# Short-convolution input product moved from the Pool engine to the Vector engine in the odd layer, with the Pool's convolution steps and weight splits rescheduled

A Trainium2 kernel in raw Bass, reviewed for correctness before it was run.

## The reference

~~~python
import jax, jax.numpy as jnp
from jax import lax
import numpy as np
D_MODEL = 1024
BATCH = 1
SEQ = 1024
DEPTH = 2
DEC_BATCH = 1
DEC_SEQ = 32
PAST_LEN = 512
CHUNK = 64
Q_BLOCK = 128
D_HEAD = 64
H_A = (D_MODEL // 2) // D_HEAD
B_WIDTH = D_MODEL // 2
G_B = 4
B_CHUNK = 128
H_C = (D_MODEL // 2) // D_HEAD
KV_C = max(1, H_C // 4)
H_IDX = 4
D_IDX = 64
TOPK_MAX = 256
D_D = D_MODEL // 2
CONV_W = 3
D_FF = 4 * D_MODEL
N_EVEN = (DEPTH + 1) // 2
N_ODD = DEPTH // 2
EPS = 1e-6
NEG = -1e30
EVEN_SPLITS = (H_A * D_HEAD, H_A * D_HEAD, H_A * D_HEAD, B_WIDTH, B_WIDTH)
ODD_SPLITS = (H_C * D_HEAD, KV_C * D_HEAD, KV_C * D_HEAD, H_IDX * D_IDX, D_IDX, H_IDX, D_D, D_D, D_D)
EVEN_IN = sum(EVEN_SPLITS)
ODD_IN = sum(ODD_SPLITS)
MIX_OUT = H_A * D_HEAD + B_WIDTH
kernel_name = 'hybrid_streaming_encoder_step'
def rms_norm(x, g):
    xf = x.astype(jnp.float32)
    y = xf * lax.rsqrt(jnp.mean(xf * xf, axis=-1, keepdims=True) + EPS)
    return (y * g.astype(jnp.float32)).astype(x.dtype)
def split_cols(z, sizes):
    offs = np.cumsum((0,) + tuple(sizes))
    return [z[..., int(offs[i]):int(offs[i + 1])] for i in range(len(sizes))]
def to_blocks(a):
    b, s = a.shape[:2]
    return jnp.moveaxis(a.reshape((b, s // Q_BLOCK, Q_BLOCK) + a.shape[2:]), 1, 0)
def from_blocks(a):
    nb, b, qb = a.shape[:3]
    return jnp.moveaxis(a, 0, 1).reshape((b, nb * qb) + a.shape[3:])
def stick_breaking(q, k, v, q_pos, k_pos):
    f32 = jnp.float32
    z = jnp.einsum('bqhd,bkhd->bhqk', q.astype(f32), k.astype(f32)) * (D_HEAD ** -0.5)
    mask = k_pos[None, :] < q_pos[:, None]
    log_stay = jnp.where(mask, jax.nn.log_sigmoid(-z), 0.0)
    csum = jnp.cumsum(log_stay, axis=-1)
    after = csum[..., -1:] - csum
    w = jnp.where(mask, jnp.exp(jax.nn.log_sigmoid(z) + after), 0.0)
    return jnp.einsum('bhqk,bkhd->bqhd', w.astype(v.dtype), v)
def dsa_attend(q, qi, wi, q_pos, k, v, ki, k_pos, top_k):
    f32 = jnp.float32
    qk_idx = jnp.einsum('bqhe,bke->bqhk', qi.astype(f32), ki.astype(f32)) * (D_IDX ** -0.5)
    score = jnp.einsum('bqhk,bqh->bqk', jax.nn.relu(qk_idx), wi.astype(f32)) * (H_IDX ** -0.5)
    admissible = (k_pos[None, :] // CHUNK) <= (q_pos[:, None] // CHUNK)
    score = jnp.where(admissible, score, NEG)
    _, idx = lax.top_k(score, top_k)
    gather = jax.vmap(lambda rows, ii: rows[ii])
    k_sel = gather(k, idx)
    v_sel = gather(v, idx)
    sel_ok = (k_pos[idx] // CHUNK) <= (q_pos[None, :, None] // CHUNK)
    b_, nq = q.shape[:2]
    qg = q.reshape(b_, nq, KV_C, H_C // KV_C, D_HEAD)
    logits = jnp.einsum('bqgrd,bqkgd->bqgrk', qg.astype(f32), k_sel.astype(f32)) * (D_HEAD ** -0.5)
    logits = jnp.where(sel_ok[:, :, None, None, :], logits, NEG)
    p = jax.nn.softmax(logits, axis=-1)
    out = jnp.einsum('bqgrk,bqkgd->bqgrd', p.astype(v.dtype), v_sel)
    return out.reshape(b_, nq, H_C, D_HEAD)
def spatial_gate(u, vb, ws, bs, fresh_partial):
    pos = jnp.arange(B_CHUNK)
    causal = (pos[None, :] // CHUNK) <= (pos[:, None] // CHUNK)
    w = ws * causal.astype(ws.dtype)
    b_, t = vb.shape[:2]
    cg = B_WIDTH // G_B
    if fresh_partial:
        vr = vb.reshape(b_, 1, t, G_B, cg)
        w = w[:, :t, :t]
        bias = bs[:, :t]
    else:
        vr = vb.reshape(b_, t // B_CHUNK, B_CHUNK, G_B, cg)
        bias = bs
    mixed = jnp.einsum('gpq,bnqgc->bnpgc', w, vr) + bias.T[:, :, None]
    return u * mixed.reshape(b_, t, B_WIDTH)
def short_conv(cin, conv_w, prev):
    b_, t = cin.shape[:2]
    if prev is None:
        prev = jnp.zeros((b_, CONV_W - 1, D_D), cin.dtype)
    padded = jnp.concatenate([prev, cin], axis=1)
    y = conv_w[0] * padded[:, 0:t]
    for j in range(1, CONV_W):
        y = y + conv_w[j] * padded[:, j:j + t]
    return y, padded[:, t:]
def even_mixer(h, w_in, gq, gk, gb, ws, bs, w_out, past_k=None, past_v=None):
    b_, t = h.shape[:2]
    q, k, v, u, vb = split_cols(h @ w_in, EVEN_SPLITS)
    q = rms_norm(q.reshape(b_, t, H_A, D_HEAD), gq)
    k = rms_norm(k.reshape(b_, t, H_A, D_HEAD), gk)
    v = v.reshape(b_, t, H_A, D_HEAD)
    if past_k is None:
        pos = jnp.arange(t)
        att = from_blocks(lax.map(lambda a: stick_breaking(a[0], k, v, a[1], pos),
                                  (to_blocks(q), pos.reshape(-1, Q_BLOCK))))
    else:
        p = past_k.shape[1]
        att = stick_breaking(q, jnp.concatenate([past_k, k], axis=1),
                             jnp.concatenate([past_v, v], axis=1),
                             p + jnp.arange(t), jnp.arange(p + t))
    u = jax.nn.gelu(u)
    vb = rms_norm(jax.nn.gelu(vb), gb)
    gated = spatial_gate(u, vb, ws, bs, past_k is not None)
    out = jnp.concatenate([att.reshape(b_, t, -1), gated], axis=-1) @ w_out
    return out, k, v, vb
def odd_mixer(h, w_in, gq, gk, conv_w, w_out, past_k=None, past_v=None, past_ki=None, past_conv=None):
    b_, t = h.shape[:2]
    q, k, v, qi, ki, wi, gate_b, gate_c, hd = split_cols(h @ w_in, ODD_SPLITS)
    q = rms_norm(q.reshape(b_, t, H_C, D_HEAD), gq)
    k = rms_norm(k.reshape(b_, t, KV_C, D_HEAD), gk)
    v = v.reshape(b_, t, KV_C, D_HEAD)
    qi = qi.reshape(b_, t, H_IDX, D_IDX)
    if past_k is None:
        pos = jnp.arange(t)
        top_k = min(TOPK_MAX, t // 4)
        att = from_blocks(lax.map(lambda a: dsa_attend(a[0], a[1], a[2], a[3], k, v, ki, pos, top_k),
                                  (to_blocks(q), to_blocks(qi), to_blocks(wi), pos.reshape(-1, Q_BLOCK))))
    else:
        p = past_k.shape[1]
        top_k = min(TOPK_MAX, (p + t) // 4)
        att = dsa_attend(q, qi, wi, p + jnp.arange(t),
                         jnp.concatenate([past_k, k], axis=1),
                         jnp.concatenate([past_v, v], axis=1),
                         jnp.concatenate([past_ki, ki], axis=1),
                         jnp.arange(p + t), top_k)
    conv, new_conv = short_conv(gate_c * hd, conv_w, past_conv)
    out = jnp.concatenate([att.reshape(b_, t, -1), gate_b * conv], axis=-1) @ w_out
    return out, k, v, ki, new_conv
def sq_relu_ffn(h, w1, w2):
    return jnp.square(jax.nn.relu(h @ w1)) @ w2
def setup_inputs(seed: int = 0) -> dict:
    key = jax.random.key(seed)
    ks = iter(jax.random.split(key, 32))
    def nrm(shape, scale=1.0):
        return jax.random.normal(next(ks), shape, jnp.float32) * scale
    def gain(shape):
        return 1.0 + 0.05 * nrm(shape)
    return {
        'x_prompt': nrm((BATCH, SEQ, D_MODEL)),
        'x_sample': nrm((DEC_BATCH, DEC_SEQ, D_MODEL)),
        'cache_a_k': nrm((N_EVEN, DEC_BATCH, PAST_LEN, H_A, D_HEAD)),
        'cache_a_v': nrm((N_EVEN, DEC_BATCH, PAST_LEN, H_A, D_HEAD)),
        'cache_c_k': nrm((N_ODD, DEC_BATCH, PAST_LEN, KV_C, D_HEAD)),
        'cache_c_v': nrm((N_ODD, DEC_BATCH, PAST_LEN, KV_C, D_HEAD)),
        'cache_c_kidx': nrm((N_ODD, DEC_BATCH, PAST_LEN, D_IDX)),
        'state_d_conv': nrm((N_ODD, DEC_BATCH, CONV_W - 1, D_D)),
        'norm_mix_g': gain((DEPTH, D_MODEL)),
        'norm_ffn_g': gain((DEPTH, D_MODEL)),
        'w_in_even': nrm((N_EVEN, D_MODEL, EVEN_IN), D_MODEL ** -0.5),
        'gq_a': gain((N_EVEN, D_HEAD)),
        'gk_a': gain((N_EVEN, D_HEAD)),
        'g_b': gain((N_EVEN, B_WIDTH)),
        'ws_b': nrm((N_EVEN, G_B, B_CHUNK, B_CHUNK), B_CHUNK ** -0.5),
        'bs_b': gain((N_EVEN, G_B, B_CHUNK)),
        'w_out_even': nrm((N_EVEN, MIX_OUT, D_MODEL), MIX_OUT ** -0.5),
        'w_in_odd': nrm((N_ODD, D_MODEL, ODD_IN), D_MODEL ** -0.5),
        'gq_c': gain((N_ODD, D_HEAD)),
        'gk_c': gain((N_ODD, D_HEAD)),
        'conv_w_d': nrm((N_ODD, CONV_W, D_D), CONV_W ** -0.5),
        'w_out_odd': nrm((N_ODD, MIX_OUT, D_MODEL), MIX_OUT ** -0.5),
        'w_ffn1': nrm((DEPTH, D_MODEL, D_FF), D_MODEL ** -0.5),
        'w_ffn2': nrm((DEPTH, D_FF, D_MODEL), D_FF ** -0.5),
    }
def reference(x_prompt, x_sample, cache_a_k, cache_a_v, cache_c_k, cache_c_v, cache_c_kidx, state_d_conv,
              norm_mix_g, norm_ffn_g, w_in_even, gq_a, gk_a, g_b, ws_b, bs_b, w_out_even,
              w_in_odd, gq_c, gk_c, conv_w_d, w_out_odd, w_ffn1, w_ffn2):
    xp, xs = x_prompt, x_sample
    ak_p, av_p, ak_s, av_s, bv_s = [], [], [], [], []
    ck_p, cv_p, ci_p, ck_s, cv_s, ci_s, dc_p, dc_s = [], [], [], [], [], [], [], []
    for i in range(DEPTH):
        j = i // 2
        hp = rms_norm(xp, norm_mix_g[i])
        hs = rms_norm(xs, norm_mix_g[i])
        if i % 2 == 0:
            lw = (w_in_even[j], gq_a[j], gk_a[j], g_b[j], ws_b[j], bs_b[j], w_out_even[j])
            mp, kp, vp, _ = even_mixer(hp, *lw)
            ms, ks_, vs_, vbs = even_mixer(hs, *lw, past_k=cache_a_k[j], past_v=cache_a_v[j])
            ak_p.append(kp); av_p.append(vp)
            ak_s.append(ks_); av_s.append(vs_); bv_s.append(vbs)
        else:
            lw = (w_in_odd[j], gq_c[j], gk_c[j], conv_w_d[j], w_out_odd[j])
            mp, kp, vp, kip, cvp = odd_mixer(hp, *lw)
            ms, ks_, vs_, kis, cvs = odd_mixer(hs, *lw, past_k=cache_c_k[j], past_v=cache_c_v[j],
                                               past_ki=cache_c_kidx[j], past_conv=state_d_conv[j])
            ck_p.append(kp); cv_p.append(vp); ci_p.append(kip); dc_p.append(cvp)
            ck_s.append(ks_); cv_s.append(vs_); ci_s.append(kis); dc_s.append(cvs)
        xp = xp + mp
        xs = xs + ms
        xp = xp + sq_relu_ffn(rms_norm(xp, norm_ffn_g[i]), w_ffn1[i], w_ffn2[i])
        xs = xs + sq_relu_ffn(rms_norm(xs, norm_ffn_g[i]), w_ffn1[i], w_ffn2[i])
    return (xp, xs,
            jnp.stack(ak_p), jnp.stack(av_p), jnp.stack(ak_s), jnp.stack(av_s),
            jnp.stack(bv_s),
            jnp.stack(ck_p), jnp.stack(cv_p), jnp.stack(ci_p),
            jnp.stack(ck_s), jnp.stack(cv_s), jnp.stack(ci_s),
            jnp.stack(dc_p), jnp.stack(dc_s))
_drawn_inputs = setup_inputs
def setup_inputs(seed=0):
    import zlib
    import numpy as np
    out = dict(_drawn_inputs(seed))
    spreads = {}
    factors = {'gq_a': 4.208, 'gq_c': 8.0}
    for name, (base, spread) in spreads.items():
        noise = np.random.default_rng([zlib.crc32(name.encode()), seed]).standard_normal(out[name].shape)
        drawn = base * np.exp(spread * noise) if base else spread * noise
        out[name] = __import__('jax').numpy.asarray(drawn.astype(out[name].dtype))
    for name, factor in factors.items():
        out[name] = (out[name] * factor).astype(out[name].dtype)
    return out
~~~

## The kernel before

This version passed the check below.

Parts that the change does not touch are left out, as marked.

~~~python
from contextlib import ExitStack
import concourse.bass as bass
from concourse import mybir
F32 = mybir.dt.float32
F32R = mybir.dt.float32r
BF16 = mybir.dt.bfloat16
I32 = mybir.dt.int32
ALU = mybir.AluOpType
ACT = mybir.ActivationFunctionType
P = 128
D = 1024
KT = D // P
TP, TS = 1024, 32
NT = TP + TS
NTT = 9
NCH, CH = 3, NT // 3
FF = 4096
PAST = 512
PT = PAST // P
HD = 64
NH = 8
EPS = 1e-6
SPMAX = 20.0
NEG = -1e30
SC_UP = 2.0 ** 24
BIG = 2.0 ** 100
QC = 512
UN = 2048
EQ, EK, EV, EU, EVB = 0, 4, 8, 12, 16
OQ, OK, OV, OKI, OB, OC, OH = 0, 4, 5, 8, 9, 13, 17
NZ = 21
ODD_UNITS = [(1024, 68), (768, 256), (0, 256), (256, 256), (512, 256),
# ... lines 33 to 35 left out
J_EIN = 1
E_UNITS = [0, 2, 4, 7, 9, 11, 13, 16, 22, 25]
E_COLS = [2048, 2304, 1536, 1792, 0, 256, 512, 768, 1024, 1280]
E_SVB, E_SQ, E_RQ, E_SK, E_RK = 6, 15, 18, 24, 27
J_EOUT = J_EIN + 31
J_F0 = J_EOUT + 8
J_N2 = J_F0 + 160
J_OI = J_N2 + 1
J_OIN = J_OI + 3
J_OS = J_OIN + 12
J_OR = J_OIN + 18
J_OOUT = J_OIN + 24
J_F1 = J_OOUT + 8
NCHUNK = FF // 256
TOPK = 256
TOPK_S = (PAST + TS) // 4
SCORE0 = [0, 0, 0] + [sum(P * (b + 1) for b in range(2, n)) for n in range(3, 9)]
SC_S = sum(P * (b + 1) for b in range(2, 8))
def tok(i):
    return i * P, (P if i < 8 else TS)
def build_encoder(nc, dram):
    ctx = ExitStack()
    with ctx:
# ... lines 59 to 61 left out
        def sem(name):
            return ctx.enter_context(nc.semaphore(name))
        ZB = NT * 4
# ... lines 65 to 69 left out
        Z = at("Z", o_z, [P, NZ, NT])
# ... lines 71 to 91 left out
        G_MIX, G_FFN, G_QA, G_KA, G_VB, G_QC, G_KC, G_CW = 0, 16, 32, 33, 34, 38, 39, 40
# ... lines 93 to 116 left out
        PS = ctx.enter_context(nc.psum_tensor("PS", [P, 8, 512], F32))
# ... lines 118 to 122 left out
        spill = nc.dram_tensor("x_spill", [P, KT * NT], F32).ap()
# ... lines 124 to 156 left out
        class Chain:
# ... lines 158 to 169 left out
            def end(self, times):
                assert self.n == self.first + self.per
                self.n, self.loop = self.first + self.per * times, 0
        def evacuated(eng, j, dj2=0):
            eng.wait_ge(set_free[j % 2], j // 2 + 1 + dj2)
        def out_start(eng, dst, src, **kw):
            eng.dma_start(dst, src, **kw).then_inc(out_dma, 16)
            outs[0] += 1
        HB = [0, 8, 16, 24, 28, 36]
# ... lines 179 to 185 left out
        def gemm_tile(pe, j, slot, nk, wcol, wstep, m, rhs, dj2=0, blk=None, between=None):
# ... lines 187 to 189 left out
            for k in range(nk):
# ... lines 191 to 194 left out
                for n, (a, b) in enumerate(((0, 0), (0, 1), (1, 0))):
                    lhs = w_sp[:, slot, a, k * wstep + wcol:k * wstep + wcol + m]
                    for c in range(NCH):
                        mm = pe.matmul(out[0:m, c, :], lhs, rhs(k, b)[:, c * CH:(c + 1) * CH],
                                       start=(k == 0 and n == 0), stop=(k == nk - 1 and n == 2))
            mm.then_inc(job_done, 1)
        def ffn_h(k, b):
            return hz[:, k, b, :] if k < 6 else h[:, k - 6, b, :]
# ... lines 203 to 207 left out
        def pe_ffn(pe, u0, j0, blkh, c0, times):
# ... lines 209 to 214 left out
            pe.wait_ge(rt_done, 3 * times - 2)
            pe.matmul(PS[:, 6, 0:TS], ones[:, :], rstd[:, TP:NT], start=True, stop=True).then_inc(ss_done, 1)
            gemm_tile(pe, j0 + 1, u0 % 2, KT, P, 256, P, ffn_h)
            def chunk(c, first_up=True, du=0, dj2=0, dh=0):
# ... lines 219 to 250 left out
        def dve_ffn(dve, ch, j0, c0, times):
# ... lines 252 to 257 left out
            def up(c, dj2=0, dj=0, dt=0, last=True):
                j = j0 if c == 0 else j0 + 2 + 10 * (c - 1)
                for t in range(2):
                    dve.wait_ge(job_done, j + t + 1 + dj)
                    dve.scalar_tensor_tensor(tri3(rbuf[:, t, :]), psz(j + t), 0.0, tri3(rstd[:, :]), ALU.max,
                                             ALU.mult).then_inc(set_free[(j + t) % 2], 1)
                    if t == 0 or last:
                        low(c, t, dt)
            def down(c, dj2=0, dj=0, dt=0, low_of=None):
                j = j0 + 2 + 10 * c + (2 if c < 15 else 0)
                for m in range(KT):
                    dve.wait_ge(job_done, j + m + 1 + dj)
                    dve.tensor_tensor(tri3(xT[:, m, :]), psz(j + m), tri3(xT[:, m, :]),
                                      ALU.add).then_inc(set_free[(j + m) % 2], 1)
# ... lines 272 to 286 left out
        NBLK = [0, 2, 3, 5]
        NJOB = {0: J_N0, 2: J_N2}
        GAIN = [G_MIX, G_FFN, G_MIX + 8, G_FFN + 8]
        def act_pre_ffn(act, n):
            for k in range(KT):
# ... lines 292 to 298 left out
                if k == 6:
                    act.wait_ge(job_done, {1: J_F0, 3: J_F1}[n])
                g = GAIN[n] + k
                act.activation(ffn_h(k, 0), xT[:, k, :], ACT.Copy, scale=gv[:, g:g + 1]).then_inc(hi_done, 1)
        def dve_pre_ffn(dve, n, j0):
            dve.wait_ge(x_back, 16 * (n // 2 + 1))
            for k in range(KT):
                dve.wait_ge(job_done, j0 + k + 1)
                dve.tensor_tensor(tri3(xT[:, k, :]), psz(j0 + k), tri3(xT[:, k, :]),
                                  ALU.add).then_inc(set_free[(j0 + k) % 2], 1)
                g = GAIN[n] + k
                dve.wait_ge(hi_done, 8 * NBLK[n] + k + 1)
                dve.scalar_tensor_tensor(ffn_h(k, 1), xT[:, k, :], gv[:, g:g + 1], ffn_h(k, 0).bitcast(F32),
                                         ALU.mult, ALU.subtract).then_inc(h_ready, 1)
                dve.wait_ge(sq_done, 8 * (n - 1) + k + 1)
                if k >= 1:
# ... lines 315 to 320 left out
        def act_x_sums(act):
# ... lines 322 to 335 left out
            act.dma_start(spill, xT[:, :, :].rearrange("p k n -> p (k n)")).then_inc(spilled, 16)
            act.wait_ge(job_done, J_N0 + 1)
            act.activation(tri3(rstd[:, :]), psz(J_N0), ACT.Copy).then_inc(set_free[J_N0 % 2], 1)
        def dve_x_lo(dve, ch):
            for k in range(KT):
                dve.wait_ge(hi_done, k + 1)
                dve.scalar_tensor_tensor(h[:, k, 1, :], xT[:, k, :], gv[:, G_MIX + k:G_MIX + k + 1],
                                         h[:, k, 0, :].bitcast(F32), ALU.mult, ALU.subtract).then_inc(h_ready, 1)
                if k == 4:
                    dve_x_diag(dve, ch)
        def dve_x_diag(dve, ch):
            dve.wait_ge(xss_done, NTT + 1)
            ch.link(dve.reciprocal(xss[:, 0, :], xss[:, 1, :]))
            for i in range(NTT):
                dve.tensor_scalar(diag[:, i, :], ident[:, :], xss[:, 0, i:i + 1], None, ALU.mult).then_inc(xd_done, 1)
        def pe_x_spread(pe):
            pe.wait_ge(xd_done, NTT)
            d = diag[:, :, :].rearrange("p i n -> p (i n)")
            for c in range(NCH):
                mm = pe.matmul(psz(J_N0)[:, c, :], ones[:, :], d[:, c * CH:(c + 1) * CH], start=True, stop=True)
            mm.then_inc(job_done, 1)
        def act_norm(act, n):
            j = NJOB[n]
# ... lines 359 to 361 left out
            act.dma_start(spill, xT[:, :, :].rearrange("p k n -> p (k n)")).then_inc(spilled, 16)
            act.wait_ge(job_done, j + 1)
            act.activation(tri3(rstd[:, :]), psz(j), ACT.Sqrt, bias=eps[:, 0:1],
                           scale=1.0 / D).then_inc(set_free[j % 2], 1)
# ... lines 366 to 368 left out
        def pe_norm(pe, n):
            j = NJOB[n]
            pe.wait_ge(set_free[j % 2], j // 2)
            for k in range(KT):
                pe.wait_ge(sq_done, 8 * (n - 1) + k + 1)
                for c in range(NCH):
                    mm = pe.matmul(psz(j)[:, c, :], ones[:, :], sq[:, k, c * CH:(c + 1) * CH],
                                   start=(k == 0), stop=(k == KT - 1))
            mm.then_inc(job_done, 1)
        def dve_norm(dve, ch, n):
            evacuated(dve, NJOB[n])
# ... lines 380 to 382 left out
            for k in range(KT + 1):
                if k < KT:
                    if k >= 4:
                        tile_ready(dve, NBLK[n], k - 4)
                    dve.scalar_tensor_tensor(hnf[:, k % 4, :], xT[:, k, :], gv[:, g0 + k:g0 + k + 1], rstd[:, :],
                                             ALU.mult, ALU.mult).then_inc(hf_done, 1)
                if k % 2:
                    dve.wait_ge(hi_done, 8 * NBLK[n] + k)
# ... lines 391 to 421 left out
        def act_root(act, r, j, cnt):
            act.wait_ge(job_done, j + 1)
            act.activation(tri3(r[0:32 * cnt, :]), psz(j)[0:32 * cnt], ACT.Sqrt,
                           bias=eps[0:32 * cnt, 0:1]).then_inc(set_free[j % 2], 1)
        def pe_sums(pe, tiles, j, q0):
            pe.wait_ge(set_free[j % 2], j // 2)
            for t, x in enumerate(tiles):
                pe.wait_ge(zsq, q0 + t + 1)
                for c in range(NCH):
                    mm = pe.matmul(psz(j)[32 * t:32 * t + 32, c, :], heads[:, :], x[:, c * CH:(c + 1) * CH],
                                   start=True, stop=True)
            mm.then_inc(job_done, 1)
        def dve_spread4(dve, ch, x):
            ch.link(dve.memset(x[:, :, :], 0.0))
# ... lines 436 to 441 left out
        def pe_spread4(pe, x, r, j, group):
            pe.wait_ge(sp4, group)
            pe.wait_ge(zr, group + 1)
            for t in range(4):
                pe.wait_ge(set_free[(j + t) % 2], (j + t) // 2)
                for c in range(NCH):
                    mm = pe.matmul(psz(j + t)[:, c, :], x[:, t, :], r[:, c * CH:(c + 1) * CH], start=True, stop=True)
                mm.then_inc(job_done, 1)
        def pe_spread(pe, r, j, cnt, group):
            pe.wait_ge(zr, group + 1)
            for t in range(cnt):
                pe.wait_ge(set_free[(j + t) % 2], (j + t) // 2)
                for c in range(NCH):
                    mm = pe.matmul(psz(j + t)[:, c, :], spread[32 * t:32 * t + 32, :],
                                   r[32 * t:32 * t + 32, c * CH:(c + 1) * CH], start=True, stop=True)
                mm.then_inc(job_done, 1)
        def dve_recip(dve, r, j, cnt):
            evacuated(dve, j)
            dve.reciprocal(r[0:32 * cnt, :], r[0:32 * cnt, :]).then_inc(zr, 1)
        def dve_scale(dve, s0, g, j, cnt):
            for t in range(cnt):
                dve.wait_ge(job_done, j + t + 1)
                dve.scalar_tensor_tensor(tri3(Z[:, s0 + t, :]), tri3(Z[:, s0 + t, :]), gv[:, g:g + 1], psz(j + t),
                                         ALU.mult, ALU.mult).then_inc(set_free[(j + t) % 2], 1)
        vb_turned, vb_read = sem("vb_turned"), sem("vb_read")
        v_turned, v_read = sem("v_turned"), sem("v_read")
# ... lines 468 to 545 left out
        def dve_spatial(dve, items):
            dve.wait_ge(g_done, 8)
            for i in items:
# ... lines 549 to 556 left out
                u = Z[:, EU:EU + 4, c0:c0 + m]
                dve.tensor_tensor(u, x, u, ALU.mult).then_inc(sg_rd, 1)
        def pe_even_proj(pe):
            def unit(n, *between):
# ... lines 561 to 571 left out
            for t in range(4):
                pe.wait_ge(zsq, t + 1)
                for c in range(NCH):
                    mm = pe.matmul(psz(j)[:, c, :], ones[:, :], Z[:, EK + t, c * CH:(c + 1) * CH],
                                   start=(t == 0), stop=(t == 3))
            mm.then_inc(job_done, 1)
            unit(3)
            unit(4, lambda: pe_vb_turns(pe, range(0, 3)), lambda: pe_vb_turns(pe, range(3, 6)))
# ... lines 580 to 588 left out
        def act_even_proj(act):
# ... lines 590 to 598 left out
            j = J_EIN + E_SVB
            act.wait_ge(job_done, j + 1)
            act.activation(tri3(r_q), psz(j), ACT.Sqrt, bias=eps[:, 0:1], scale=1.0 / 512).then_inc(set_free[j % 2], 1)
            gelu(7, EU + 2)
# ... lines 603 to 611 left out
        def dve_even_proj(dve, ch):
# ... lines 613 to 615 left out
            def out(j, s):
                j += J_EIN
                dve.wait_ge(job_done, j + 1)
                dve.tensor_tensor(tri3(Z[:, s, :]), psz(j), tri3(rstd[:, :]), ALU.mult)\
                   .then_inc(set_free[j % 2], 1)
# ... lines 621 to 626 left out
            for t in range(4):
                dve.scalar_tensor_tensor(Z[:, EVB + t, :], Z[:, EVB + t, :], gv[:, G_VB + t:G_VB + t + 1],
                                         r_q, ALU.mult, ALU.mult).then_inc(zn, 1)
            out(7, EU + 2)
            out(8, EU + 3)
# ... lines 632 to 654 left out
        STEPS = [(p_, qc_, kt_) for p_ in range(4) for qc_ in range(2) for kt_ in range(4 * qc_ + 3, -1, -1)]
        NP = len(STEPS)
        STEPS += [(None, None, kt_) for kt_ in range(4, -1, -1)]
        NS = len(STEPS)
# ... lines 659 to 678 left out
        CT = [sum(not last(x) for x in range(s + 1)) for s in range(NS)]
# ... lines 680 to 774 left out
        def dve_stick(dve, ch):
# ... lines 776 to 780 left out
            for it in range(NS + 6):
                s = it - 3
                if 0 <= s < NS:
                    dve.wait_ge(a_s, s + 1)
                    z = cut(zs[s % 5], s)
                    dve.scalar_tensor_tensor(z, cut(PS[:, 4:6, :], s), -1.0, z, ALU.mult, ALU.add).then_inc(a_t, 1)
                if it < NS:
                    dve.wait_ge(a_z, 2 * it + 2)
# ... lines 789 to 825 left out
        def pool_stick(pool):
            for s in range(NS):
# ... lines 828 to 833 left out
                if s >= 3:
                    pool.wait_ge(a_s, s - 2)
                    pool.wait_ge(a_ct, CT[s - 3])
                pool.tensor_scalar(hi, x, 1.0, 1.0, ALU.mult, ALU.mult).then_inc(a_hi, 1)
                pool.wait_ge(a_hi, s + 1)
                pool.tensor_tensor(lo, x, hi.bitcast(F32), ALU.subtract).then_inc(a_lo, 1)
# ... lines 840 to 867 left out
        O_SQ = 16
# ... lines 869 to 876 left out
        NPAIR = 36
        BLOCKS = [0, 1, 2, 3, 4, 5, 6, 7, 8]
        ROWS = [P] * 6 + [TS]
        SC0 = [SCORE0[b] for b in range(2, 8)] + [SC_S]
        SCN = [P * (b + 1) for b in range(2, 8)] + [PAST + TS]
        ACT_BLOCKS, DVE_BLOCKS = (5, 4, 3), (2, 1, 6, 0)
        def banks(b, n, m):
            return PS[0:m, b:b + 2, :].rearrange("p b n -> p (b n)")[:, 0:n]
        def act_z_evac(act, j0, s0, n, func):
            Zf = Z[:, :, :].rearrange("p s n -> p (s n)")
            with act.Fori(0, n // 2) as i:
                for t in range(2):
                    act.wait_ge(job_done, j0 + t + 1 + i * 2)
                    dst = Zf[:, bass.ds(i * (2 * NT) + (s0 + t) * NT, NT)]
                    act.activation(tri3(dst), psz(j0 + t), func).then_inc(set_free[(j0 + t) % 2], 1)
        def pe_odd_sums(pe):
            pe.wait_ge(set_free[J_OS % 2], J_OS // 2)
            for t in (0, 4, 1, 2, 3):
                pe.wait_ge(zsq, 13 + t)
                g = 32 * (t % 4)
                for c in range(NCH):
                    mm = pe.matmul(psz(J_OS)[g:g + 32, c, :], (heads5 if t == 4 else heads)[:, :],
                                   Z[:, O_SQ + t, c * CH:(c + 1) * CH], start=(t != 4), stop=(t != 0))
            mm.then_inc(job_done, 1)
        def pe_odd_spread(pe):
            pe.wait_ge(sp4, 2)
            pe.wait_ge(zr, 3)
            for t in range(5):
                j = J_OR + t
                pe.wait_ge(set_free[j % 2], j // 2)
                for c in range(NCH):
                    mm = pe.matmul(psz(j)[:, c, :], spread5[:, t, :], r_o[:, c * CH:(c + 1) * CH], start=True, stop=True)
                mm.then_inc(job_done, 1)
        def pe_scores(pe):
            for n2 in range(14):
# ... lines 912 to 933 left out
        def pe_odd(pe):
            hh = lambda k, b: h[:, k, b, :]
            gemm_in_unit(pe, U_OIN, J_OI, widths=(68,), blk=3)
            pe.wait_ge(w_split, U_OIN + 2)
            gemm_tile(pe, J_OI + 1, (U_OIN + 1) % 2, KT, 0, 256, P, hh)
            evacuated(pe, J_OI)
# ... lines 940 to 961 left out
            gemm_in_unit(pe, U_OIN + 9, J_OIN + 15)
            pe.wait_ge(w_split, U_OIN + 11)
            gemm_tile(pe, J_OIN + 17, (U_OIN + 10) % 2, KT, 0, 256, P, hh)
            pe_odd_spread(pe)
# ... lines 966 to 1055 left out
        def act_odd(act, ch):
            act.wait_ge(job_done, J_OI + 1)
            act.activation(tri3(kiD[0:64, :]), psz(J_OI)[0:64], ACT.Copy)
            act.activation(tri3(Z[0:68, OKI, :]), psz(J_OI)[0:68], ACT.Copy).then_inc(set_free[J_OI % 2], 1)
            for t in range(2):
                j = J_OI + 1 + t
                act.wait_ge(job_done, j + 1)
                act.activation(tri3(qi[:, t, :]), psz(j), ACT.Copy).then_inc(set_free[j % 2], 1)
            for n in range(28):
# ... lines 1065 to 1079 left out
            for t in range(12):
                for _ in range(3):
                    if n < 32:
                        count(n)
                        n += 1
                act.wait_ge(job_done, J_OIN + t + 1)
                act.activation(tri3(Z[:, (OQ if t < 6 else OB - 6) + t, :]), psz(J_OIN + t),
                               ACT.Copy).then_inc(set_free[(J_OIN + t) % 2], 1)
# ... lines 1088 to 1091 left out
            for j, s in ((13, OB + 6), (14, OB + 7), (15, OB + 8), (16, OB + 9), (17, OB + 10), (23, OB + 11)):
                act.wait_ge(job_done, J_OIN + j + 1)
                act.activation(tri3(Z[:, s, :]), psz(J_OIN + j), ACT.Copy).then_inc(set_free[(J_OIN + j) % 2], 1)
            for n in range(3):
# ... lines 1096 to 1128 left out
        def dve_odd(dve, ch):
            dve.wait_ge(i_tp, 1)
            for i0, n, m, b in ((0, 7, P, 7), (7, 1, P, 6), (8, 1, TS, 6)):
                c = (i0 % 7) * 68
                src = PS[0:m, b, c:c + n * 68].rearrange("p (i d) -> p i d", d=68)
                dve.tensor_copy(kitok[0:m, i0:i0 + n, :], src[:, :, 0:HD]).then_inc(i_rd, 1)
                dve.tensor_scalar(wi[0:m, i0:i0 + n, :], src[:, :, HD:68], SC_UP * 4 ** -0.5, None, ALU.mult).then_inc(i_rd, 1)
            dve.wait_ge(i_tp, 2)
            dve.tensor_copy(kipT[:, :], PS[:, 6, :]).then_inc(i_rd, 1)
            dve.wait_ge(i_rd, 7)
            for n in range(28):
# ... lines 1140 to 1145 left out
                if hh == 0:
                    dve.tensor_scalar(s, x, w, None, ALU.mult).then_inc(i_acc, 1)
                else:
                    dve.wait_ge(i_acc, n)
                    dve.scalar_tensor_tensor(s, x, w, s, ALU.mult, ALU.add).then_inc(i_acc, 1)
                if hh == 3 and bi < 6:
                    dve.wait_ge(i_acc, n + 1)
                    ch.link(dve.memset(score[0:64, SC0[bi] + SCN[bi] - 64:SC0[bi] + SCN[bi]], NEG))
            CNT, KV, KEPT, THR, UP, LOW = range(2, 8)
# ... lines 1155 to 1216 left out
            ch.link(dve.tensor_tensor(u(KEPT), f(CNT), f(KV), ALU.is_ge))
            ch.link(dve.copy_predicated(u(THR), u(KEPT), u(UP)))
            LE = CNT
            for bi in range(7):
                m, n, k = ROWS[bi], SCN[bi], TOPK if bi < 6 else TOPK_S
                s = score[0:m, SC0[bi]:SC0[bi] + n]
                le, eq, rank = (sel[0:m, r, 0:n] for r in range(3))
                thr, room = bs_[0:m, THR, bi:bi + 1], bs_[0:m, LE, bi:bi + 1]
                ch.link(dve.tensor_scalar(le, s, thr, 0.0, ALU.is_le, ALU.add, accum_out=room))
                ch.mark(dve.tensor_scalar(room, room, k - n + 0.5, BIG, ALU.add, ALU.mult))
                ch.link(dve.tensor_scalar(eq, s, thr, BIG, ALU.is_equal, ALU.mult))
                ch.link(dve.tensor_tensor_scan(rank, eq, eq, 0.0, ALU.add, ALU.max))
                ch.link(dve.scalar_tensor_tensor(eq, rank, room, eq, ALU.is_le, ALU.mult))
                ch.link(dve.scalar_tensor_tensor(s, le, -BIG, eq, ALU.mult, ALU.add))
            dve_recip(dve, r_o, J_OS, 4)
            ch.link(dve.memset(spread5[:, :, :], 0.0))
            for t in range(4):
                r = slice(32 * t, 32 * t + 32)
                ch.mark(dve.tensor_copy(spread5[r, t, :], spread[r, :]))
            ch.sync()
            for rows, half, x in ((4, 1, 1.0), (3, 1, 0.0), (3, 0, 1.0)):
                ch.link(dve.memset(spread5[0:rows, 4, 64 * half:64 * half + 64], x))
            dve.memset(spread5[0:2, 4, 0:64], 0.0).then_inc(sp4, 1)
            dve_scale(dve, OQ, G_QC, J_OR, 4)
            dve_scale(dve, OK, G_KC, J_OR + 4, 1)
            for n in range(3):
                i = n * 3
                dve.wait_ge(c_tp, n + 1)
                if n < 2:
                    dve.tensor_copy(vtc[:, i:i + 3, :], PS[:, 4 + n, 0:3 * P].rearrange("p (i d) -> p i d", i=3)).then_inc(c_rd[0], 1)
                else:
                    dve.tensor_copy(vtc[:, 6:8, :], PS[:, 4 + n, 0:2 * P].rearrange("p (i d) -> p i d", i=2)).then_inc(c_rd[0], 1)
                    dve.tensor_copy(vtc[0:TS, 8, :], PS[0:TS, 4 + n, 2 * P:3 * P]).then_inc(c_rd[0], 1)
            ch.link(dve.memset(m01[:, :, :], 0.0))
            ch.mark(dve.memset(m01[0:64, 0, 64:128], NEG))
            ch.mark(dve.memset(m01[0:64, 1, 192:256], NEG))
            ch.sync()
            for it in range(NPAIR + 4):
                if 1 <= it <= NPAIR:
                    i = it - 1
                    m = P if i < 32 else TS
                    dve.wait_ge(c_e, 2 * i + 2)
                    dve.reciprocal(st[0:m, 2, 2 * i:2 * i + 2], st[0:m, 1, 2 * i:2 * i + 2]).then_inc(c_r, 1)
                if it < NPAIR:
                    b = BLOCKS[it // 4]
                    m, n = (P, (b + 1) * P) if b < 8 else (TS, PAST + TS)
                    mask = m01[:, b, 0:n] if b < 2 else score[0:m, SC0[b - 2]:SC0[b - 2] + n]
                    for e in range(2):
                        t = 2 * it + e
                        dve.wait_ge(c_l, t + 1)
                        if t >= 6:
                            dve.wait_ge(c_t, t - 5)
                        dve.tensor_tensor_reduce(Lb[0:m, t % 6, 0:n], banks(2 * e, n, m), mask, -HD ** -0.5, 3e38,
                                                 ALU.add, ALU.min, st[0:m, 0, t:t + 1]).then_inc(c_m, 1)
                if 2 <= it < NPAIR + 2:
                    pt_out(dve, 2 * (it - 2) + 1)
                if it >= 7 and it % 4 == 3:
                    q = it // 4 - 1
                    c0, m = tok(BLOCKS[q])
                    dve.wait_ge(c_pv, 4 * q + 4)
                    dve.tensor_copy(Z[:, OQ:OQ + 4, c0:c0 + m],
                                    PS[:, 6 + q % 2, :].rearrange("p (k q) -> p k q", k=4)[:, :, 0:m]).then_inc(c_at, 1)
            dve_mix(dve, 4, [0, 1, 2, 3, 9, 10, 11, 12])
            dve_pre_ffn(dve, 3, J_OOUT)
        def pool_odd(pool):
            pool.wait_ge(job_done, J_OOUT)
            pool.memset(cinp[:, :, 0:2], 0.0).then_inc(cv_done, 1)
            pool.wait_ge(cst_in, 32)
            evacuated(pool, J_OOUT - 1)
            evacuated(pool, J_OOUT - 2)
            for z0, z1, c in ((0, TP, 2), (TP, NT, TP + 4)):
                pool.tensor_tensor(cinp[:, :, c:c + z1 - z0], Z[:, OC:OC + 4, z0:z1], Z[:, OH:OH + 4, z0:z1],
                                   ALU.mult).then_inc(cv_done, 1)
            pool.wait_ge(cv_done, 3)
            def conv(n):
                k, n = n // 7, n % 7
                if n or k:
                    pool.wait_ge(y_done, 7 * k + n)
                w = gv[:, G_CW + 4 * ((n + 1) // 2) + k:G_CW + 4 * ((n + 1) // 2) + k + 1] if n < 5 else None
                if n == 0:
                    ins = pool.tensor_scalar(yc[:, :], cinp[:, k, 0:NT + 2], w, 1.0, ALU.mult, ALU.mult)
                elif n in (1, 3):
                    j = (n + 1) // 2
                    ins = pool.tensor_scalar(ytap[:, :], cinp[:, k, j:j + NT + 2], w, 1.0, ALU.mult, ALU.mult)
                elif n in (2, 4):
                    ins = pool.tensor_tensor(yc[:, :], yc[:, :], ytap[:, :], ALU.add)
                else:
                    z0, z1, y0 = (0, TP, 0) if n == 5 else (TP, NT, TP + 2)
                    z = Z[:, OB + k, z0:z1]
                    ins = pool.tensor_tensor(z, z, yc[:, y0:y0 + z1 - z0], ALU.mult)
                ins.then_inc(y_done, 1)
            for i in range(NPAIR):
                m, n = (P, (BLOCKS[i // 4] + 1) * P) if i < 32 else (TS, PAST + TS)
                pool.wait_ge(c_r, i + 1)
                for t in (2 * i, 2 * i + 1):
                    x = Lb[0:m, t % 6, 0:n]
                    pool.tensor_scalar(x, x, st[0:m, 2, t:t + 1], 1.0, ALU.mult, ALU.mult).then_inc(c_n, 1)
                if i < 28:
                    conv(i)
        def sp_odd(sp_, weights):
            w = cols(dram["w_in_odd"][0])
            def unit(n):
                c, width = ODD_UNITS[n]
                weights(U_OIN + n, w[:, :, c:c + width], width)
            unit(0)
            unit(1)
            ki = dram["cache_c_kidx"][0, 0].rearrange("(i p) d -> p i d", p=P)
            sp_.wait_ge(job_done, J_N2 + 1)
            for e in range(2):
                sp_.dma_start(kipt[:, :, 64 * e:64 * e + 64], ki).then_inc(kip_in, 16)
            evacuated(sp_, J_OI)
            sp_.dma_start(kiD[64:128, :], Z[0:64, OKI, :]).then_inc(kid_in, 16)
            unit(2)
            unit(3)
            sp_.wait_ge(i_rd, 7)
            sp_.dma_start(dram["new_c_kidx_prompt"][0, 0].rearrange("(i p) d -> p i d", p=P),
                          kitok[:, 0:8, :]).then_inc(ki_out, 16)
            sp_.dma_start(dram["new_c_kidx_sample"][0, 0], kitok[0:TS, 8, :]).then_inc(ki_out, 16)
            for n in range(4, 11):
                unit(n)
            for n in range(2):
                weights(U_OOUT + n, cols(dram["w_out_odd"][0])[:, :, n * 256:(n + 1) * 256])
            sp_.wait_ge(zr, 3)
            kc = dram["cache_c_k"][0, 0].rearrange("(i p) g d -> g p i d", p=P)
            for n in range(2):
                for g in range(2):
                    e = g if n == 0 else 1 - g
                    sp_.dma_start(kptc[:, n, :, 64 * e:64 * e + 64], kc[g]).then_inc(cp_in, 16)
            evacuated(sp_, J_OR + 4)
            sp_.dma_start(kS[64:128, :], Z[0:64, OK, :]).then_inc(ks_in, 16)
            sp_.dma_start(kS[0:64, :], Z[64:128, OK, :]).then_inc(ks_in, 16)
            sp_.wait_ge(job_done, J_OOUT)
            sp_.dma_start(vptc[:, :, :], dram["cache_c_v"][0, 0].rearrange("(i p) g d -> p i (g d)", p=P)).then_inc(vp_in, 16)
            for j in range(2):
                sp_.dma_start(cinp[:, :, TP + 2 + j], dram["state_d_conv"][0, 0, j].rearrange("(k p) -> p k", p=P),
                              allow_slow_non_contiguous=True).then_inc(cst_in, 16)
            sp_.wait_ge(c_rd[0], 4)
            sp_.wait_ge(c_rd[1], 4)
            for name, x in (("new_c_v", vtc), ("new_c_k", ktc)):
                sp_.dma_start(dram[name + "_prompt"][0, 0].rearrange("(i p) g d -> p i (g d)", p=P),
                              x[:, 0:8, :]).then_inc(out_c, 16)
                sp_.dma_start(dram[name + "_sample"][0, 0].rearrange("t g d -> t (g d)"),
                              x[0:TS, 8, :]).then_inc(out_c, 16)
            sp_.wait_ge(cv_done, 3)
            for name, c in (("prompt", TP), ("sample", NT + 2)):
                for j in range(2):
                    sp_.dma_start(dram["new_d_conv_" + name][0, 0, j].rearrange("(k p) -> p k", p=P),
                                  cinp[:, :, c + j], allow_slow_non_contiguous=True).then_inc(out_c, 16)
            for n in range(2, 4):
                weights(U_OOUT + n, cols(dram["w_out_odd"][0])[:, :, n * 256:(n + 1) * 256])
        out_vb = sem("out_vb")
        y_tp = sem("y_tp")
        y_rd = [sem("y_dve"), sem("y_act")]
        out_k, out_v = sem("out_k"), sem("out_v")
        block = ctx.enter_context(nc.Block())
        cols = lambda w: w.rearrange("(k p) n -> p k n", p=P)
        rows = lambda w: w.rearrange("(r p) n -> p r n", p=P)
        stage_in = [stage[:, s, :].rearrange("p (k n) -> p k n", k=KT) for s in range(2)]
        stage_dn = [stage[:, s, :].rearrange("p (k n) -> p k n", k=2) for s in range(2)]
        CONSTS = 5
        @block.sync
        def _(sp_):
            xp = dram["x_prompt"][0].rearrange("(i p) d -> i p d", p=P)
            for i in range(NTT):
                src = xp[i] if i < 8 else dram["x_sample"][0]
                sp_.dma_start(xtok[0:tok(i)[1], i, :], src).then_inc(x_in[i], 16)
            loads = [(gv[:, G_FFN:G_FFN + 16], dram["norm_ffn_g"].rearrange("l (k p) -> p (l k)", p=P)),
                     (gv[:, G_VB:G_VB + 4], dram["g_b"].rearrange("a (k p) -> p (a k)", p=P)),
                     (gv[:, G_CW:G_CW + 12], dram["conv_w_d"][0].rearrange("j (k p) -> p (j k)", p=P))]
            for c, name in ((G_QA, "gq_a"), (G_KA, "gk_a"), (G_QC, "gq_c"), (G_KC, "gk_c")):
                for e in range(2):
                    loads.append((gv[64 * e:64 * e + 64, c:c + 1], dram[name].rearrange("a d -> d a")))
            for dst, src in loads:
                sp_.dma_start(dst, src, allow_slow_non_contiguous=True).then_inc(vecs, 16)
            def weights(u, src, width=256, du=0):
                s = u % 2
                if u >= 2:
# ... lines 1394 to 1412 left out
            sp_.dma_start(dram["new_b_v_sample"][0, 0], vbs[0:TS, :]).then_inc(out_vb, 16)
            sp_.wait_ge(job_done, J_EIN + 27)
            sp_.dma_start(kpt[:, :, :], dram["cache_a_k"][0, 0].rearrange("(i p) h d -> p i (h d)", p=P)).then_inc(b_in, 16)
            sp_.dma_start(vpt[:, :, :], dram["cache_a_v"][0, 0].rearrange("(i p) h d -> p i (h d)", p=P)).then_inc(b_in, 16)
# ... lines 1417 to 1441 left out
        def _(pool):
# ... lines 1443 to 1455 left out
            def last_job(u):
# ... lines 1457 to 1461 left out
                if U_OIN <= u < U_OOUT:
                    n = u - U_OIN
                    return J_OI + 2 * n + (0 if n < 8 else 1 if n < 10 else 6)
                u0, j0 = (U_F0, J_F0) if u < U_OIN else (U_F1, J_F1)
                n = u - u0
                if n == 0:
                    return j0 + 1
                if n == 31:
                    return j0 + 159
                return j0 + 2 + 10 * ((n - 1) // 2) + (1 if n % 2 else 9)
            def split(u, du=0, ds=0, dj=0):
                s = u % 2
                pool.wait_ge(w_stage[s], 16 * (u // 2 + 1) + ds)
                if u >= 2:
                    pool.wait_ge(job_done, last_job(u - 2) + 1 + dj)
                for q in range(0, UN, 512):
                    pool.tensor_tensor(w_sp[:, s, 0, q:q + 512], stage[:, s, q:q + 512],
                                       ones[:, 0:1].to_broadcast([P, 512]), ALU.mult).then_inc(w_hi_done, 1)
                for q in range(0, UN, 512):
                    pool.wait_ge(w_hi_done, 4 * u + q // 512 + 1 + 4 * du)
                    lo = pool.tensor_tensor(w_sp[:, s, 1, q:q + 512], stage[:, s, q:q + 512],
                                            w_sp[:, s, 0, q:q + 512].bitcast(F32), ALU.subtract)
                lo.then_inc(w_split, 1)
            def split_ffn(u0):
                for n in range(3):
                    split(u0 + n)
                with pool.Fori(0, NCHUNK - 2) as i:
                    for n in (3, 4):
                        split(u0 + n, du=i * 2, ds=i * 16, dj=i * 10)
                split(u0 + 31)
            pool.wait_ge(consts, CONSTS)
            split(0)
            for u in range(1, U_EOUT + 2):
                split(u)
            pool_stick(pool)
            for u in range(U_EOUT + 2, U_F0):
                split(u)
            split_ffn(U_F0)
            split(U_OIN)
            pool_norm(pool, 2)
            for u in range(U_OIN + 1, U_OOUT + 2):
                split(u)
            pool_odd(pool)
            for u in range(U_OOUT + 2, U_F1):
                split(u)
            split_ffn(U_F1)
        @block.scalar
        def _(act):
            ch = Chain(act, act_step)
            act.dma_start(gv[:, G_MIX:G_MIX + 16], dram["norm_mix_g"].rearrange("l (k p) -> p (l k)", p=P),
                          allow_slow_non_contiguous=True).then_inc(vmix, 16)
            act.dma_start(stage_in[0], cols(dram["w_in_even"][0])[:, :, E_COLS[0]:E_COLS[0] + 256]).then_inc(w_stage[0], 16)
            act.wait_ge(consts, CONSTS)
            act_x_sums(act)
            act_even_proj(act)
            act_v_turns(act)
            read_k_turns(act, 1)
            act.preload_act_table_set("natural_log_exp_and_others")
            act_stick(act, ch)
            act.wait_ge(out_k, 32)
            act_mix(act, 1, [0, 1, 2, 3, 12, 13, 14, 15], att_a, 1, out_v, 32)
            act_pre_ffn(act, 1)
            act_ffn(act, ch, J_F0, 0, 1)
            act_norm(act, 2)
            act.wait_ge(spilled, 32)
            act_odd(act, ch)
            act_pre_ffn(act, 3)
            act_ffn(act, ch, J_F1, 32, 2)
            for i in range(1, NTT, 2):
                act.wait_ge(y_tp, i + 1)
                act.activation(xtok[0:tok(i)[1], i, :].rearrange("p (b n) -> p b n", b=2),
                               PS[0:tok(i)[1], 2 * (i % 4):2 * (i % 4) + 2, :], ACT.Copy).then_inc(y_rd[1], 1)
        @block.vector
        def _(dve):
            ch = Chain(dve, dve_step)
            dve.memset(xss[:, :, :], 1.0).then_inc(xss_set, 1)
            ch.link(dve.memset(heads[:, :], 0.0))
# ... lines 1539 to 1604 left out
_INS = ["x_prompt", "x_sample", "cache_a_k", "cache_a_v", "cache_c_k", "cache_c_v", "cache_c_kidx", "state_d_conv",
        "norm_mix_g", "norm_ffn_g", "w_in_even", "gq_a", "gk_a", "g_b", "ws_b", "bs_b", "w_out_even",
        "w_in_odd", "gq_c", "gk_c", "conv_w_d", "w_out_odd", "w_ffn1", "w_ffn2"]
_OUTS = [("y_prompt", (1, TP, D)), ("y_sample", (1, TS, D)),
# ... lines 1609 to 1616 left out
def kernel(**inputs):
# ... lines 1618 to 1623 left out
    for name in _INS:
        a = _np.ascontiguousarray(inputs[name])
        arrays[f"in_{name}"] = a
        dram[name] = nc.dram_tensor(f"in_{name}", a.shape, _mybir.dt.from_np(a.dtype), kind="ExternalInput").ap()
    for name, shape in _OUTS:
        dram[name] = nc.dram_tensor(f"out_{name}", shape, _mybir.dt.float32, kind="ExternalOutput").ap()
# ... lines 1630 to 1633 left out
~~~

## The change

The Pool engine is a bottleneck around the odd layer's sparse attention, so the elementwise product `gate_c * hd` that fills `cinp` is moved to the Vector engine. It is cut into one sample piece and four prompt pieces, placed in the first five trips of the pair loop. Pool then starts normalising attention rows at once and runs the convolution in pairs 8 to 31, each channel block released by its own `cv_done` count. One weight split moves ahead of `pool_norm(pool, 2)` and one moves behind `pool_odd`, so that Pool waits less on either side.

~~~diff
--- before.py
+++ after.py
@@ -1246,8 +1246,9 @@
                     dve.tensor_copy(vtc[:, i:i + 3, :], PS[:, 4 + n, 0:3 * P].rearrange("p (i d) -> p i d", i=3)).then_inc(c_rd[0], 1)
                 else:
                     dve.tensor_copy(vtc[:, 6:8, :], PS[:, 4 + n, 0:2 * P].rearrange("p (i d) -> p i d", i=2)).then_inc(c_rd[0], 1)
                     dve.tensor_copy(vtc[0:TS, 8, :], PS[0:TS, 4 + n, 2 * P:3 * P]).then_inc(c_rd[0], 1)
+            dve.memset(cinp[:, :, 0:2], 0.0).then_inc(cv_done, 1)
             ch.link(dve.memset(m01[:, :, :], 0.0))
             ch.mark(dve.memset(m01[0:64, 0, 64:128], NEG))
             ch.mark(dve.memset(m01[0:64, 1, 192:256], NEG))
             ch.sync()
@@ -1267,8 +1268,14 @@
                         if t >= 6:
                             dve.wait_ge(c_t, t - 5)
                         dve.tensor_tensor_reduce(Lb[0:m, t % 6, 0:n], banks(2 * e, n, m), mask, -HD ** -0.5, 3e38,
                                                  ALU.add, ALU.min, st[0:m, 0, t:t + 1]).then_inc(c_m, 1)
+                if it == 0:
+                    dve.tensor_tensor(cinp[:, :, TP + 4:TP + 4 + TS], Z[:, OC:OC + 4, TP:NT], Z[:, OH:OH + 4, TP:NT],
+                                      ALU.mult).then_inc(cv_done, 1)
+                if 1 <= it < 5:
+                    dve.tensor_tensor(cinp[:, it - 1, 2:2 + TP], Z[:, OC + it - 1, 0:TP], Z[:, OH + it - 1, 0:TP],
+                                      ALU.mult).then_inc(cv_done, 1)
                 if 2 <= it < NPAIR + 2:
                     pt_out(dve, 2 * (it - 2) + 1)
                 if it >= 7 and it % 4 == 3:
                     q = it // 4 - 1
@@ -1278,19 +1285,12 @@
                                     PS[:, 6 + q % 2, :].rearrange("p (k q) -> p k q", k=4)[:, :, 0:m]).then_inc(c_at, 1)
             dve_mix(dve, 4, [0, 1, 2, 3, 9, 10, 11, 12])
             dve_pre_ffn(dve, 3, J_OOUT)
         def pool_odd(pool):
-            pool.wait_ge(job_done, J_OOUT)
-            pool.memset(cinp[:, :, 0:2], 0.0).then_inc(cv_done, 1)
-            pool.wait_ge(cst_in, 32)
-            evacuated(pool, J_OOUT - 1)
-            evacuated(pool, J_OOUT - 2)
-            for z0, z1, c in ((0, TP, 2), (TP, NT, TP + 4)):
-                pool.tensor_tensor(cinp[:, :, c:c + z1 - z0], Z[:, OC:OC + 4, z0:z1], Z[:, OH:OH + 4, z0:z1],
-                                   ALU.mult).then_inc(cv_done, 1)
-            pool.wait_ge(cv_done, 3)
             def conv(n):
                 k, n = n // 7, n % 7
+                if n == 0:
+                    pool.wait_ge(cv_done, k + 3)
                 if n or k:
                     pool.wait_ge(y_done, 7 * k + n)
                 w = gv[:, G_CW + 4 * ((n + 1) // 2) + k:G_CW + 4 * ((n + 1) // 2) + k + 1] if n < 5 else None
                 if n == 0:
@@ -1310,10 +1310,13 @@
                 pool.wait_ge(c_r, i + 1)
                 for t in (2 * i, 2 * i + 1):
                     x = Lb[0:m, t % 6, 0:n]
                     pool.tensor_scalar(x, x, st[0:m, 2, t:t + 1], 1.0, ALU.mult, ALU.mult).then_inc(c_n, 1)
-                if i < 28:
-                    conv(i)
+                if 8 <= i < 32:
+                    k, n = (i - 8) // 6, (i - 8) % 6
+                    conv(7 * k + n)
+                    if n == 5:
+                        conv(7 * k + 6)
         def sp_odd(sp_, weights):
             w = cols(dram["w_in_odd"][0])
             def unit(n):
                 c, width = ODD_UNITS[n]
@@ -1356,9 +1359,9 @@
                 sp_.dma_start(dram[name + "_prompt"][0, 0].rearrange("(i p) g d -> p i (g d)", p=P),
                               x[:, 0:8, :]).then_inc(out_c, 16)
                 sp_.dma_start(dram[name + "_sample"][0, 0].rearrange("t g d -> t (g d)"),
                               x[0:TS, 8, :]).then_inc(out_c, 16)
-            sp_.wait_ge(cv_done, 3)
+            sp_.wait_ge(cv_done, 6)
             for name, c in (("prompt", TP), ("sample", NT + 2)):
                 for j in range(2):
                     sp_.dma_start(dram["new_d_conv_" + name][0, 0, j].rearrange("(k p) -> p k", p=P),
                                   cinp[:, :, c + j], allow_slow_non_contiguous=True).then_inc(out_c, 16)
@@ -1497,13 +1500,14 @@
             for u in range(U_EOUT + 2, U_F0):
                 split(u)
             split_ffn(U_F0)
             split(U_OIN)
+            split(U_OIN + 1)
             pool_norm(pool, 2)
-            for u in range(U_OIN + 1, U_OOUT + 2):
+            for u in range(U_OIN + 2, U_OOUT + 1):
                 split(u)
             pool_odd(pool)
-            for u in range(U_OOUT + 2, U_F1):
+            for u in range(U_OOUT + 1, U_F1):
                 split(u)
             split_ffn(U_F1)
         @block.scalar
         def _(act):
~~~

## The check

The check is the build for the chip, then a run in the instruction-level simulator with its race detector on. The run must end, and the outputs must be finite and agree with the reference within bounds. The ways it can end:

A. it passes
B. a data race: two accesses to the same memory (SBUF, PSUM or DRAM) that nothing orders, a PSUM bank conflict among them
C. a semaphore race: a wait that different increments can meet, or an increment or clear that is not ordered with a wait and can change what the wait sees
D. deadlock or hang: instructions wait on each other for ever, whether the build finds the cycle, the simulator stops, or the run times out
E. NaN or inf turns up in an output or on the way
F. wrong values: finite, but they differ from the reference by more than the check allows
G. a read of memory that was never written or still holds another tile's data, or an access out of bounds
H. the build refuses the kernel: no space, an operand or instruction that the hardware rules do not allow, or a check of the builder such as low-precision accumulation
I. the chip stops the program with an error

## The review, before the run

**`cinp`, by column.** The buffer has three kinds of writer.
- Columns 0:2 (zeros) are now written by `dve.memset(cinp[:, :, 0:2], 0.0)`.
- Columns 2:TP+2 and TP+4:TP+4+TS (products) are now written by DVE, in trips 1 to 4 and trip 0.
- Columns TP+2 and TP+3 (the past convolution state) are still written by two SP DMAs, `sp_.dma_start(cinp[:, :, TP + 2 + j], dram["state_d_conv"]...)`, which increment `cst_in` by 16 each.

**Pool reads.** `conv` reads `cinp[:, k, 0:NT + 2]`, then `cinp[:, k, j:j + NT + 2]` for j = 1 and 2. With TP = 1024 and NT = 1056, tap 0 covers columns 0 to 1057. State columns 1026 and 1027 lie inside all three taps.

**What orders those reads after the state DMAs.** Before the change, `pool.wait_ge(cst_in, 32)` did. The change deletes it and puts no `cst_in` wait elsewhere. The new gate is `pool.wait_ge(cv_done, k + 3)`. `cv_done` is raised only by DVE: memset 1, sample product 2, channel blocks 3 to 6. DVE does not wait on `cst_in` in any added line, since its own writes miss those columns.

**Indirect order.**
- SP does not wait for the state DMAs after issuing them.
- `vp_in` belongs to a DMA issued earlier, so its completion says nothing about the state DMAs.
- The Trainium skill's DMA page says that DMAs on one queue or engine are not ordered by completion, and that only the full semaphore count shows the data has landed.
- `c_r`, `c_n` and `y_done` come from compute engines that never saw `cst_in`.

Starting at pair 8 makes the DMA likely to have landed, so the numbers may be right. That is timing, not order: the DMA write and the Pool read are unordered on the same bytes, which a race detector reports. An unshown, pre-existing `cst_in` wait on another engine could save it, but no shown line gives another engine a reason for one.

**DVE reads of `Z[:, OC..]` and `Z[:, OH..]`.** The explicit `evacuated(pool, J_OOUT - 1)` and `- 2` are gone. J_OIN = 204, so job 227 fills OH+3 and ACT evacuates it. DVE has waited for `c_tp` 3, whose transposes land in banks 4 to 6. Those appear to include job 227's set, so PE should have waited for ACT's evacuation first. Job 226 is evacuated by DVE's own `dve_scale`. Probably safe, though the PE lines are not shown.

**Old users of `cinp`'s bytes.** The dropped `pool.wait_ge(job_done, J_OOUT)` looks covered in the same way by `c_tp`, if the transposes follow job 227 on PE.

**Counts.** Block k needs `cv_done` k+3: k = 0 waits for 3, k = 3 waits for 6. SP's wait for 6 precedes the output DMAs. Safe.

**`y_done`.** Pairs 8 to 31 give 24 trips, six per channel block, with the seventh step added at n == 5. All 28 steps run in order, and all but the first wait on 7k+n. Safe.

**Moved splits.** `split(U_OIN + 1)` needs `job_done` 200, which FFN 0 reaches, and SP issues `unit(1)` before its `J_N2` wait. `split(U_OOUT + 1)` after `pool_odd` delays `weights(U_OOUT + 3)`, which SP issues last in `sp_odd`. No cycle found.

**Numerics and shapes.** The products are the same fp32 multiplies, and [P,4,32] and [P,1024] operands agree. Nothing here points to wrong values or a build refusal.

The place that deserves the least trust is the first `conv` step of each channel block, where the state columns are read without `cst_in`.

A 12%, B 77%, C 3%, D 3%, E 1%, F 1%, G 2%, H 1%, I 0%

Forecast: B

## The result

The version failed with a data race.

~~~text
RaceCondition: Single-core race (core 0)
READ(cinp_113) without proper synchronization with prior op WRITE(cinp_113) that updates cst_in to 16, but this READ only waited on cst_in >= 0. The prior op is SDMA packets on HWDGE queue of SP (qSPDynamicHW) engines 0,1,2,3,4,5,6,7,8,9,10,11,12,13,14,15 (#99 on engine 0).
Prior Instruction I-266 :  SP DMACopy out=[dt.float32@cinp_113_set+1026:[[4240, 128], [1060, 4], [1, 1]]] in=[dt.float32@in_state_d_conv_set:[[1, 128], [128, 4], [1, 1]]] queue=qSPDynamicHW mode=Copy oob_is_err=True cce_op=AluOpType.bypass single_packet=False ant_dge_precooked=True  update:S[cst_in]+=16
Current Instruction I-1188 :  PL TensorScalarPtr wait:S[cv_done]>=3 out=[dt.float32@yc_115_set:[[1058, 128], [1, 1058]]] in=[dt.float32@cinp_113_set:[[4240, 128], [1, 1058]], dt.float32@gv_65_set+40:[[64, 128], [1, 1]], 1] op0=AluOpType.mult reverse0=False op1=AluOpType.mult reverse1=False apply_transpose=False is_tensor_scalar_addr=False is_scalar_tensor_tensor=False is_tensor_tensor_scan=False negate_second_output=False  update:S[y_done]++1
~~~

## The repair

A later version passed the same check. Against the failing version:

~~~diff
--- before.py
+++ after.py
@@ -1282,20 +1282,18 @@
                     c0, m = tok(BLOCKS[q])
                     dve.wait_ge(c_pv, 4 * q + 4)
                     dve.tensor_copy(Z[:, OQ:OQ + 4, c0:c0 + m],
                                     PS[:, 6 + q % 2, :].rearrange("p (k q) -> p k q", k=4)[:, :, 0:m]).then_inc(c_at, 1)
             dve_mix(dve, 4, [0, 1, 2, 3, 9, 10, 11, 12])
             dve_pre_ffn(dve, 3, J_OOUT)
         def pool_odd(pool):
             def conv(n):
                 k, n = n // 7, n % 7
-                if n == 0:
-                    pool.wait_ge(cv_done, k + 3)
                 if n or k:
                     pool.wait_ge(y_done, 7 * k + n)
                 w = gv[:, G_CW + 4 * ((n + 1) // 2) + k:G_CW + 4 * ((n + 1) // 2) + k + 1] if n < 5 else None
                 if n == 0:
                     ins = pool.tensor_scalar(yc[:, :], cinp[:, k, 0:NT + 2], w, 1.0, ALU.mult, ALU.mult)
                 elif n in (1, 3):
                     j = (n + 1) // 2
                     ins = pool.tensor_scalar(ytap[:, :], cinp[:, k, j:j + NT + 2], w, 1.0, ALU.mult, ALU.mult)
                 elif n in (2, 4):
@@ -1305,18 +1303,21 @@
                     z = Z[:, OB + k, z0:z1]
                     ins = pool.tensor_tensor(z, z, yc[:, y0:y0 + z1 - z0], ALU.mult)
                 ins.then_inc(y_done, 1)
             for i in range(NPAIR):
                 m, n = (P, (BLOCKS[i // 4] + 1) * P) if i < 32 else (TS, PAST + TS)
                 pool.wait_ge(c_r, i + 1)
                 for t in (2 * i, 2 * i + 1):
                     x = Lb[0:m, t % 6, 0:n]
                     pool.tensor_scalar(x, x, st[0:m, 2, t:t + 1], 1.0, ALU.mult, ALU.mult).then_inc(c_n, 1)
+                if i == 8:
+                    pool.wait_ge(cst_in, 32)
+                    pool.wait_ge(cv_done, 6)
                 if 8 <= i < 32:
                     k, n = (i - 8) // 6, (i - 8) % 6
                     conv(7 * k + n)
                     if n == 5:
                         conv(7 * k + 6)
         def sp_odd(sp_, weights):
             w = cols(dram["w_in_odd"][0])
             def unit(n):
                 c, width = ODD_UNITS[n]
~~~

## Which parts matter

Each of these was run through the same check:

- only the part of the repair at lines 1291 to 1292 (from `if n == 0:`) of the failing version: failed with a data race, as before
- only the part of the repair at lines 1314 to 1314 (from `if 8 <= i < 32:`) of the failing version: passed the check

## Why

The fault is a deleted wait. The old `pool_odd` had `pool.wait_ge(cst_in, 32)` near its start, between the Pool's own writes of `cinp`. When those writes moved to the Vector engine, the wait was removed with them and placed nowhere else.

The wait did not serve the product. The products fill columns 2 to 1025 and 1028 to 1059. The state columns are filled by two DMAs from SP, `cinp[:, :, TP + 2 + j]` with TP = 1024, so columns 1026 and 1027. The reader that needs them is `conv`, which stayed on Pool.

The message matches the first convolution step:

- The read takes `gv` at offset 40, which is `G_CW` with tap 0 and k = 0. It writes `yc` with 1058 elements and reads `cinp` from column 0 for 1058 elements, which is `cinp[:, k, 0:NT + 2]`.
- It waits on `cv_done` >= 3, which is `k + 3` for k = 0. With `k, n = (i - 8) // 6, (i - 8) % 6` this is pair trip i = 8.
- The prior write is the DMA at `cinp` offset 1026, j = 0. It covers column 1026 of all four channel blocks and raises `cst_in` by 16.
- "only waited on cst_in >= 0" says that nothing behind the read, direct or through another engine, waited on `cst_in`.

The new gate cannot supply the order. `cv_done` is raised only by DVE: once by the memset, once by the sample product and four times by the channel blocks. DVE does not need the state columns and, as the message shows, brings no `cst_in` order with it. The second DMA, at column 1027, lies in the same read; the tool reports one pair only.

The repair has two parts, and the runs decide between them. The part at line 1314 adds, before the first convolution step, `pool.wait_ge(cst_in, 32)` and `pool.wait_ge(cv_done, 6)`. Alone, it passed. Two DMAs of 16 each make 32, the full count, so both state columns have landed before any tap reads them. Later steps follow on Pool behind the same wait. This is a cure and not a silenced check.

The part at lines 1291 to 1292 removes the per-block wait on `cv_done`. Alone, it still failed with a data race. It has nothing to do with the cure. It becomes allowed because `cv_done` >= 6 at trip 8 already covers k + 3 for k = 0 to 3.

The `cst_in` wait alone, with the `k + 3` waits kept, is the smallest repair the evidence supports (not run). The runs added both waits together, so they do not separate them, though the message names only `cst_in`.

The other deletions did no harm under the check. The passing version still lacks the two `evacuated` waits and `pool.wait_ge(job_done, J_OOUT)`, and it keeps the moved weight splits. Which lines order the DVE's reads of `Z` and its first writes of `cinp` is not settled, because the Tensor engine's lines for that stretch are left out.

## On a chip

The fault could do harm on a chip: by the Trainium skill's page "DMA: Bandwidth & Descriptors", only the full semaphore count shows that a DMA's data has landed. If the state DMA were late, Pool would read whatever those bytes held before, and by the indices in `conv` the first two sample tokens' convolution would be wrong in the channel blocks already read. Pair trip 8 probably comes well after the DMA's issue, so wrong values may be rare; no chip run is shown.

## The review in hindsight

The review was right, and named both the buffer and the semaphore. The deciding step was to split `cinp` by column into three writers and to ask, for each, what orders Pool's reads after it. That separated the state columns 1026 and 1027 from the product columns, and showed that `cv_done`, raised only by DVE, says nothing about `cst_in`.

It then looked at the indirect paths: `vp_in` belongs to a DMA issued earlier, the DMA page says that DMAs on one queue are not ordered by completion, and `c_r`, `c_n` and `y_done` come from compute engines. It also kept apart "the numbers may be right" and "ordered", which is why it forecast B and not F or A. The step it distrusted most, the first `conv` step of a channel block, is the instruction in the message, for block 0.

It rated the dropped `evacuated` waits as probably safe and found no cycle in the moved splits. The repaired version passed without restoring them, so that agrees with the run. No real flaw shows.

## What to carry to other kernels

When work moves from one engine to another, list every wait that stood beside it and ask which later reader each wait served. A wait next to a write may protect a read that stays on the old engine, as `cst_in` did here.
For a buffer with several writers, check each reader against each writer by column range: a semaphore raised by one engine's compute gives no order against the write of a DMA issued from SP, as here, that no wait before the increment shows to have landed. A DMA's data is known to be there only at the full count, here 2 × 16 = 32.
